# Overlapping the tail of the final fast output group with the third 512-column product, with a cap on how far weights are split ahead

A Trainium2 kernel in Tile, reviewed for correctness before it was run.

## The reference

~~~python
import math
import jax, jax.numpy as jnp
from jax import lax
import numpy as np
D_MODEL = 2048
BATCH = 1
SEQ = 256
DEPTH = 2
N_EVEN = (DEPTH + 1) // 2
N_ODD = DEPTH // 2
SSD_WIDTH = D_MODEL
SSD_HEAD_DIM = 64
SSD_HEADS = SSD_WIDTH // SSD_HEAD_DIM
SSD_GROUPS = 4
SSD_STATE = 128
SSD_CONV = 4
SSD_CHUNK = 256
SSD_CONV_DIM = SSD_WIDTH + 2 * SSD_GROUPS * SSD_STATE
ATT_HEADS = 16
ATT_HEAD_DIM = 128
ATT_WIDTH = ATT_HEADS * ATT_HEAD_DIM
MOBA_BLOCK = 256
MOBA_TOPK = 3
MOBA_Q_CHUNK = 64
ROPE_THETA = 500000.0
ROPE_DIM = ATT_HEAD_DIM // 4
_Z_END = SSD_WIDTH
_XBC_END = _Z_END + SSD_CONV_DIM
_DT_END = _XBC_END + SSD_HEADS
_Q_END = _DT_END + ATT_WIDTH
_K_END = _Q_END + ATT_WIDTH
_V_END = _K_END + ATT_WIDTH
IN0_WIDTH = _V_END + ATT_WIDTH
SPLITS0 = (_Z_END, _XBC_END, _DT_END, _Q_END, _K_END, _V_END)
MIX0_WIDTH = SSD_WIDTH + ATT_WIDTH
S5_WIDTH = D_MODEL
S5_GROUP = 16
S5_GROUPS = S5_WIDTH // S5_GROUP
S5_STATE = 64
S5_SCAN_CHUNK = 128
S5_C_STD = 0.5
DEEPNORM_ALPHA = (2 * DEPTH) ** 0.25
DEEPNORM_BETA = (8 * DEPTH) ** -0.25
LN_EPS = 1e-5
RMS_EPS = 1e-5
NEG_INF = -1e30
kernel_name = 'hybrid_ssd_moba_s5_deepnorm'
def layer_norm(x, g, b):
    xf = x.astype(jnp.float32)
    mu = jnp.mean(xf, axis=-1, keepdims=True)
    var = jnp.mean(jnp.square(xf - mu), axis=-1, keepdims=True)
    y = (xf - mu) * lax.rsqrt(var + LN_EPS) * g.astype(jnp.float32) + b.astype(jnp.float32)
    return y.astype(x.dtype)
def rms_norm(x, g):
    xf = x.astype(jnp.float32)
    return xf * lax.rsqrt(jnp.mean(jnp.square(xf), axis=-1, keepdims=True) + RMS_EPS) * g.astype(jnp.float32)
def causal_depthwise_conv(x, w, b):
    k = w.shape[0]
    y = lax.conv_general_dilated(x, w[:, None, :].astype(x.dtype), window_strides=(1,),
                                 padding=[(k - 1, 0)], dimension_numbers=('NWC', 'WIO', 'NWC'),
                                 feature_group_count=x.shape[-1])
    return y + b.astype(x.dtype)
def segsum(a):
    t = a.shape[-1]
    cs = jnp.cumsum(a, axis=-1)
    diff = cs[..., :, None] - cs[..., None, :]
    return jnp.where(jnp.tril(jnp.ones((t, t), dtype=bool)), diff, -jnp.inf)
def ssd_chunked_scan(x, a, b, c):
    bsz, s, h, p = x.shape
    g, n = b.shape[-2:]
    r = h // g
    pad = (-s) % SSD_CHUNK
    x = jnp.pad(x, ((0, 0), (0, pad), (0, 0), (0, 0)))
    a = jnp.pad(a, ((0, 0), (0, pad), (0, 0)))
    b = jnp.pad(b, ((0, 0), (0, pad), (0, 0), (0, 0)))
    c = jnp.pad(c, ((0, 0), (0, pad), (0, 0), (0, 0)))
    nc, l = (s + pad) // SSD_CHUNK, SSD_CHUNK
    x = x.reshape(bsz, nc, l, g, r, p)
    a = a.reshape(bsz, nc, l, g, r).transpose(0, 3, 4, 1, 2)
    b = b.reshape(bsz, nc, l, g, n)
    c = c.reshape(bsz, nc, l, g, n)
    a_cum = jnp.cumsum(a, axis=-1)
    decay = jnp.exp(segsum(a))
    cb = jnp.einsum('bclgn,bcsgn->bcgls', c, b)
    y_diag = jnp.einsum('bcgls,bgrcls,bcsgrp->bclgrp', cb, decay, x)
    decay_to_end = jnp.exp(a_cum[..., -1:] - a_cum)
    states = jnp.einsum('bclgn,bgrcl,bclgrp->bcgrpn', b, decay_to_end, x)
    states = jnp.concatenate([jnp.zeros_like(states[:, :1]), states], axis=1)
    chunk_decay = jnp.exp(segsum(jnp.pad(a_cum[..., -1], ((0, 0), (0, 0), (0, 0), (1, 0)))))
    states = jnp.einsum('bgrzc,bcgrpn->bzgrpn', chunk_decay, states)[:, :-1]
    y_off = jnp.einsum('bclgn,bcgrpn,bgrcl->bclgrp', c, states, jnp.exp(a_cum))
    y = (y_diag + y_off).reshape(bsz, nc * l, h, p)
    return y[:, :s]
def apply_partial_rotary(x, pos):
    half = ROPE_DIM // 2
    inv_freq = ROPE_THETA ** (-(jnp.arange(half, dtype=jnp.float32) * 2.0 / ROPE_DIM))
    ang = pos.astype(jnp.float32)[:, None] * inv_freq[None, :]
    cos = jnp.cos(ang)[None, :, None, :]
    sin = jnp.sin(ang)[None, :, None, :]
    xr = x[..., :ROPE_DIM].astype(jnp.float32)
    x1, x2 = xr[..., :half], xr[..., half:]
    rot = jnp.concatenate([x1 * cos - x2 * sin, x1 * sin + x2 * cos], axis=-1)
    return jnp.concatenate([rot.astype(x.dtype), x[..., ROPE_DIM:]], axis=-1)
def moba_attention(q, k, v):
    bsz, s, h, dh = q.shape
    s_pad = -(-s // MOBA_BLOCK) * MOBA_BLOCK
    padw = ((0, 0), (0, s_pad - s), (0, 0), (0, 0))
    q, k, v = jnp.pad(q, padw), jnp.pad(k, padw), jnp.pad(v, padw)
    nb = s_pad // MOBA_BLOCK
    n_sel = min(MOBA_TOPK, nb - 1)
    scale = dh ** -0.5
    kb = k.reshape(bsz, nb, MOBA_BLOCK, h, dh).transpose(0, 3, 1, 2, 4)
    vb = v.reshape(bsz, nb, MOBA_BLOCK, h, dh).transpose(0, 3, 1, 2, 4)
    k_mean = jnp.mean(kb.astype(jnp.float32), axis=3)
    b_ix = jnp.arange(bsz)[:, None, None]
    h_ix = jnp.arange(h)[None, None, :]
    blk_ids = jnp.arange(nb)
    def query_chunk(ci):
        start = ci * MOBA_Q_CHUNK
        blk = start // MOBA_BLOCK
        qc = lax.dynamic_slice_in_dim(q, start, MOBA_Q_CHUNK, axis=1).astype(jnp.float32)
        qpos = start + jnp.arange(MOBA_Q_CHUNK)
        blk_start = blk * MOBA_BLOCK
        k_own = lax.dynamic_slice_in_dim(k, blk_start, MOBA_BLOCK, axis=1).astype(jnp.float32)
        v_own = lax.dynamic_slice_in_dim(v, blk_start, MOBA_BLOCK, axis=1).astype(jnp.float32)
        kpos = blk_start + jnp.arange(MOBA_BLOCK)
        s_own = jnp.einsum('bqhd,bkhd->bqhk', qc, k_own) * scale
        causal = (kpos[None, :] <= qpos[:, None])[None, :, None, :]
        s_own = jnp.where(causal, s_own, NEG_INF)
        if n_sel == 0:
            p = jax.nn.softmax(s_own, axis=-1)
            return jnp.einsum('bqhk,bkhd->bqhd', p, v_own).astype(q.dtype)
        gate = jnp.einsum('bqhd,bhnd->bqhn', qc, k_mean)
        gate = jnp.where((blk_ids < blk)[None, None, None, :], gate, NEG_INF)
        _, top_i = lax.top_k(gate, n_sel)
        valid = jnp.arange(n_sel) < blk
        scores = []
        for r in range(n_sel):
            k_r = kb[b_ix, h_ix, top_i[..., r]].astype(jnp.float32)
            s_r = jnp.einsum('bqhd,bqhkd->bqhk', qc, k_r) * scale
            scores.append(jnp.where(valid[r], s_r, NEG_INF))
        scores.append(s_own)
        p = jax.nn.softmax(jnp.concatenate(scores, axis=-1), axis=-1)
        out = jnp.einsum('bqhk,bkhd->bqhd', p[..., n_sel * MOBA_BLOCK:], v_own)
        for r in range(n_sel):
            v_r = vb[b_ix, h_ix, top_i[..., r]].astype(jnp.float32)
            out = out + jnp.einsum('bqhk,bqhkd->bqhd', p[..., r * MOBA_BLOCK:(r + 1) * MOBA_BLOCK], v_r)
        return out.astype(q.dtype)
    out = lax.map(query_chunk, jnp.arange(s_pad // MOBA_Q_CHUNK))
    out = out.transpose(1, 0, 2, 3, 4).reshape(bsz, s_pad, h, dh)
    return out[:, :s]
def ssd_moba_mixer(x, w_in, conv_w, conv_b, dt_bias, a_log, d_skip, norm_g, w_out):
    bsz, s, _ = x.shape
    f32 = jnp.float32
    z, xbc, dt, q, k, v, gate = jnp.split(x @ w_in, SPLITS0, axis=-1)
    xbc = jax.nn.silu(causal_depthwise_conv(xbc, conv_w, conv_b))
    xs, bm, cm = jnp.split(xbc, (SSD_WIDTH, SSD_WIDTH + SSD_GROUPS * SSD_STATE), axis=-1)
    dt = jax.nn.softplus(dt.astype(f32) + dt_bias.astype(f32))
    a = -jnp.exp(a_log.astype(f32))
    xh = xs.astype(f32).reshape(bsz, s, SSD_HEADS, SSD_HEAD_DIM)
    y = ssd_chunked_scan(xh * dt[..., None], dt * a,
                         bm.astype(f32).reshape(bsz, s, SSD_GROUPS, SSD_STATE),
                         cm.astype(f32).reshape(bsz, s, SSD_GROUPS, SSD_STATE))
    y = (y + d_skip.astype(f32)[:, None] * xh).reshape(bsz, s, SSD_WIDTH)
    y_a = rms_norm(y * jax.nn.silu(z.astype(f32)), norm_g).astype(x.dtype)
    pos = jnp.arange(s)
    q = apply_partial_rotary(q.reshape(bsz, s, ATT_HEADS, ATT_HEAD_DIM), pos)
    k = apply_partial_rotary(k.reshape(bsz, s, ATT_HEADS, ATT_HEAD_DIM), pos)
    v = v.reshape(bsz, s, ATT_HEADS, ATT_HEAD_DIM)
    y_b = moba_attention(q, k, v).reshape(bsz, s, ATT_WIDTH) * jax.nn.silu(gate)
    return jnp.concatenate([y_a, y_b], axis=-1) @ w_out
def _linear_recurrence(e1, e2):
    a1, b1 = e1
    a2, b2 = e2
    return a1 * a2, a2 * b1 + b2
def s5_ssm(u, lam_re, lam_im, log_dt, b_re, b_im, c_re, c_im, d_skip):
    bsz, s, w = u.shape
    f32 = jnp.float32
    lam = lax.complex(lam_re.astype(f32), lam_im.astype(f32))
    dt = jnp.exp(log_dt.astype(f32))[:, None]
    lam_bar = jnp.exp(lam * dt)
    b_bar = ((lam_bar - 1.0) / lam)[..., None] * lax.complex(b_re.astype(f32), b_im.astype(f32))
    c_mat = lax.complex(c_re.astype(f32), c_im.astype(f32))
    nch = s // S5_SCAN_CHUNK
    ug = u.astype(f32).reshape(bsz, nch, S5_SCAN_CHUNK, S5_GROUPS, S5_GROUP).transpose(1, 0, 2, 3, 4)
    def step(h, u_blk):
        bu = jnp.einsum('gnm,blgm->blgn', b_bar, u_blk.astype(jnp.complex64))
        bu = bu.at[:, 0].add(lam_bar * h)
        a = jnp.broadcast_to(lam_bar, bu.shape)
        _, hs = lax.associative_scan(_linear_recurrence, (a, bu), axis=1)
        y = jnp.einsum('gmn,blgn->blgm', c_mat, hs).real
        return hs[:, -1], y
    h0 = jnp.zeros((bsz, S5_GROUPS, S5_STATE), jnp.complex64)
    _, ys = lax.scan(step, h0, ug)
    y = ys.transpose(1, 0, 2, 3, 4).reshape(bsz, s, w)
    return (y + d_skip.astype(f32) * u.astype(f32)).astype(u.dtype)
def s5_mixer(x, w_in, lam_re, lam_im, log_dt, b_re, b_im, c_re, c_im, d_skip, w_glu, w_out):
    u, gate = jnp.split(x @ w_in, 2, axis=-1)
    y = jax.nn.gelu(s5_ssm(u, lam_re, lam_im, log_dt, b_re, b_im, c_re, c_im, d_skip))
    ga, gb = jnp.split(y @ w_glu, 2, axis=-1)
    y = ga * jax.nn.sigmoid(gb)
    return (y * jax.nn.silu(gate)) @ w_out
def setup_inputs(seed: int = 0) -> dict:
    key = jax.random.key(seed)
    ks = jax.random.split(key, 24)
    f32 = jnp.float32
    def nrm(k, shape, std):
        return jax.random.normal(k, shape, f32) * std
    x = nrm(ks[0], (BATCH, SEQ, D_MODEL), 1.0)
    in0_w = nrm(ks[1], (N_EVEN, D_MODEL, IN0_WIDTH), D_MODEL ** -0.5)
    conv_w = nrm(ks[2], (N_EVEN, SSD_CONV, SSD_CONV_DIM), SSD_CONV ** -0.5)
    conv_b = nrm(ks[3], (N_EVEN, SSD_CONV_DIM), 0.01)
    dt0 = jnp.exp(jax.random.uniform(ks[4], (N_EVEN, SSD_HEADS), f32, math.log(1e-3), math.log(1e-1)))
    dt_bias = dt0 + jnp.log(-jnp.expm1(-dt0))
    a_log = jnp.log(jax.random.uniform(ks[5], (N_EVEN, SSD_HEADS), f32, 1.0, 16.0))
    ssd_d = 1.0 + nrm(ks[6], (N_EVEN, SSD_HEADS), 0.1)
    ssd_norm_g = 1.0 + nrm(ks[7], (N_EVEN, SSD_WIDTH), 0.02)
    out0_w = nrm(ks[8], (N_EVEN, MIX0_WIDTH, D_MODEL), DEEPNORM_BETA * MIX0_WIDTH ** -0.5)
    in1_w = nrm(ks[9], (N_ODD, D_MODEL, 2 * S5_WIDTH), D_MODEL ** -0.5)
    s5_lam_re = -0.5 + nrm(ks[10], (N_ODD, S5_GROUPS, S5_STATE), 0.01)
    s5_lam_im = math.pi * jnp.arange(S5_STATE, dtype=f32) + nrm(ks[11], (N_ODD, S5_GROUPS, S5_STATE), 0.01)
    s5_log_dt = jax.random.uniform(ks[12], (N_ODD, S5_GROUPS), f32, math.log(1e-3), math.log(1e-1))
    s5_b_re = nrm(ks[13], (N_ODD, S5_GROUPS, S5_STATE, S5_GROUP), (2 * S5_GROUP) ** -0.5)
    s5_b_im = nrm(ks[14], (N_ODD, S5_GROUPS, S5_STATE, S5_GROUP), (2 * S5_GROUP) ** -0.5)
    s5_c_re = nrm(ks[15], (N_ODD, S5_GROUPS, S5_GROUP, S5_STATE), S5_C_STD)
    s5_c_im = nrm(ks[16], (N_ODD, S5_GROUPS, S5_GROUP, S5_STATE), S5_C_STD)
    s5_d = nrm(ks[17], (N_ODD, S5_WIDTH), 1.0)
    glu_w = nrm(ks[18], (N_ODD, S5_WIDTH, 2 * S5_WIDTH), S5_WIDTH ** -0.5)
    out1_w = nrm(ks[19], (N_ODD, S5_WIDTH, D_MODEL), DEEPNORM_BETA * S5_WIDTH ** -0.5)
    ln_g = 1.0 + nrm(ks[20], (DEPTH, D_MODEL), 0.02)
    ln_b = nrm(ks[21], (DEPTH, D_MODEL), 0.02)
    return {'x': x, 'in0_w': in0_w, 'conv_w': conv_w, 'conv_b': conv_b, 'dt_bias': dt_bias,
            'a_log': a_log, 'ssd_d': ssd_d, 'ssd_norm_g': ssd_norm_g, 'out0_w': out0_w,
            'in1_w': in1_w, 's5_lam_re': s5_lam_re, 's5_lam_im': s5_lam_im, 's5_log_dt': s5_log_dt,
            's5_b_re': s5_b_re, 's5_b_im': s5_b_im, 's5_c_re': s5_c_re, 's5_c_im': s5_c_im,
            's5_d': s5_d, 'glu_w': glu_w, 'out1_w': out1_w, 'ln_g': ln_g, 'ln_b': ln_b}
def reference(x, in0_w, conv_w, conv_b, dt_bias, a_log, ssd_d, ssd_norm_g, out0_w,
              in1_w, s5_lam_re, s5_lam_im, s5_log_dt, s5_b_re, s5_b_im, s5_c_re, s5_c_im,
              s5_d, glu_w, out1_w, ln_g, ln_b):
    for layer in range(DEPTH):
        i = layer // 2
        if layer % 2 == 0:
            h = ssd_moba_mixer(x, in0_w[i], conv_w[i], conv_b[i], dt_bias[i], a_log[i],
                               ssd_d[i], ssd_norm_g[i], out0_w[i])
        else:
            h = s5_mixer(x, in1_w[i], s5_lam_re[i], s5_lam_im[i], s5_log_dt[i], s5_b_re[i],
                         s5_b_im[i], s5_c_re[i], s5_c_im[i], s5_d[i], glu_w[i], out1_w[i])
        x = layer_norm(DEEPNORM_ALPHA * x + h, ln_g[layer], ln_b[layer])
    return x
_drawn_inputs = setup_inputs
def setup_inputs(seed=0):
    import zlib
    import numpy as np
    out = dict(_drawn_inputs(seed))
    spreads = {}
    factors = {'conv_b': 8.0,
     'ssd_d': 2.685,
     'ssd_norm_g': 8.0,
     's5_lam_re': 8.0,
     's5_b_re': 3.141,
     's5_b_im': 3.16,
     's5_c_re': 3.181,
     's5_c_im': 3.121}
    for name, (base, spread) in spreads.items():
        noise = np.random.default_rng([zlib.crc32(name.encode()), seed]).standard_normal(out[name].shape)
        drawn = base * np.exp(spread * noise) if base else spread * noise
        out[name] = __import__('jax').numpy.asarray(drawn.astype(out[name].dtype))
    for name, factor in factors.items():
        out[name] = (out[name] * factor).astype(out[name].dtype)
    return out
~~~

## The kernel before

This version passed the check below.

Parts that the change does not touch are left out, as marked.

~~~python
import math
from collections import deque
from contextlib import ExitStack
import numpy as np
import concourse.bass as bass
from concourse import mybir
F32 = mybir.dt.float32
F32R = mybir.dt.float32r
AF = mybir.ActivationFunctionType
OP = mybir.AluOpType
PSUM = bass.MemoryType.PSUM
DRAM = bass.MemoryType.DRAM
P = 128
S = 256
D = 2048
KT = D // P
UK = 2
CU = KT // UK
ALPHA = 4.0 ** 0.25
NKEEP = 6
FAST = [2, 3]
STEPS = [0, 1, 4, 2, 5, 6, 3, 7]
NR = 4
# ... lines 24 to 26 left out
FIRST = 3
EPS = 1e-5
NEG = -1e30
SCALE = 128.0 ** -0.5
MAGIC = 12582912.0
# ... lines 32 to 34 left out
PI_LIM = 3.1415925
SLOT = np.array([[8 * (q // 4) + 4 * (q % 2) + 2 * ((q // 2 % 2) ^ h) + q // 2 % 2 for q in range(64)] for h in range(2)])
DUP = np.concatenate([SLOT[:, 4 * b : 4 * b + 4].reshape(-1) for b in range(16)])
GORDER = [16 * h + p + 8 * i for h in range(8) for p in range(8) for i in range(2)]
CONST = {}
PARAM = {}
# ... lines 41 to 46 left out
NCONST = _fields(CONST, [("ident", 128), ("causal", 256), ("tril", 128), ("smask", 4),
                         ("kmask", 16), ("sgn", 2), ("rope", 256)])
NPARAM = _fields(PARAM, [("convw", 96), ("convb", 24), ("normg", 16), ("ln0g", 16), ("ln0b", 16),
# ... lines 50 to 81 left out
def _layout(inp):
# ... lines 83 to 95 left out
    for h in range(4):
        cols += [(_chunk if i == 2 else _chunk4)(m[:, 512 * h : 512 * h + 512]) for i, m in enumerate((q, k, v, g))]
    a["wi0"] = np.concatenate(cols, 0)
    w = f["out0_w"][0].reshape(32, P, D)
# ... lines 100 to 105 left out
    w = np.stack([gw[:, :512].reshape(D, 2, 256), gw[:, 2048:2560].reshape(D, 2, 256)], 2)
    first = [0, 1, 2, 3, 4, 5, 8, 9, 10, 11, 12, 13, 6, 7, 14, 15]
    w = _chunk(w.reshape(D, 1024))
    blocks = [_blocks(gw[:, 512 * g : 512 * g + 512], gw[:, 2048 + 512 * g : 2560 + 512 * g], STEPS) for g in (1, 2, 3)]
    a["wglu"] = np.concatenate([w[first]] + blocks, 0)
    w = f["out1_w"][0]
    a["wo1"] = np.concatenate([_blocks(w[:, :512], w[:, 512:1024], STEPS2), _chunk(w[:, 1024:])], 0)
# ... lines 113 to 132 left out
    a["s5p"] = np.stack([two(f["s5_lam_re"][0]), two(f["s5_lam_im"][0]), two(f["s5_log_dt"][0][:, None])], 1)
    d = f["s5_d"][0].reshape(128, 16)[GORDER].reshape(64, 2, 16, 1).copy()
    d[1::2] = d[1::2, ::-1].copy()
    put("s5d", np.broadcast_to(d, (64, 2, 16, 4)).reshape(64, P).T)
    a["params"] = pr
# ... lines 138 to 145 left out
def trunk(tc, io, out):
    nc = tc.nc
    V, A, G, T = nc.vector, nc.scalar, nc.gpsimd, nc.tensor
# ... lines 149 to 152 left out
    with ExitStack() as top:
        enter = top.enter_context
        cst = enter(tc.tile_pool(name="cst", bufs=1))
        slot = enter(tc.tile_pool(name="slot", bufs=1))
        st = enter(tc.tile_pool(name="st", bufs=4))
        main = enter(tc.tile_pool(name="main", bufs=1, space=PSUM))
        dram = enter(tc.tile_pool(name="dram", bufs=1, space=DRAM))
        ct = cst.tile([P, NCONST], F32, name="consts")
        pt = cst.tile([P, NPARAM], F32, name="params")
# ... lines 162 to 168 left out
        def aux():
            return auxp.tile([P, 512], F32, tag="aux", name=nm("aux"))
        def big(tag, shape, dt=F32):
            return slot.tile(shape, dt, tag=tag, name=nm(tag))
        units = []
        for name in ("wi0", "wo0", "wi1", "wglu", "wo1"):
            units += [io[name][i] for i in range(io[name].shape[0])]
        ready = {}
        special = {}
        nsplit = [0]
        early = {}
        splits = {}
        keep = [None, range(0)]
        lastraw = [None]
        lastmm = [None]
# ... lines 184 to 195 left out
        def split_high(n, raw, wh):
            with inline(A):
                ins = A.activation(wh, raw, AF.Copy)
            if A in line:
                line[A] = ins
            return ins
        def split(n, raw, wh, wl, high=None):
            high = high or split_high(n, raw, wh)
            with inline(V):
                low = V.tensor_tensor(wl, raw, wh.bitcast(F32), op=OP.subtract)
            if V in line:
                line[V] = low
            splits[n] = (high, low)
            ready[n] = (wh, wl)
            nsplit[0] += 1
        def split_to(i):
            while nsplit[0] <= min(i, len(units) - 1):
                n = nsplit[0]
                if n in early:
                    early.pop(n)()
                if n in special:
                    special.pop(n)(n)
                    continue
                raw = st.tile([P, UK, 512], F32, tag="raw", name=nm("raw"))
                if n == 0:
                    wh = st.tile([P, UK, 512], F32R, tag="wh", name=nm("wh"))
                    wl = st.tile([P, UK, 512], F32R, tag="wl", name=nm("wl"))
                    for k in range(UK):
                        chained(nc.sync, nc.sync.dma_start, raw[:, k, :], units[n][:, k * 512 : k * 512 + 512])
                    for k in range(UK):
                        xpart(k)
                        chained(A, A.activation, wh[:, k, :], raw[:, k, :], AF.Copy)
                        chained(V, V.tensor_tensor, wl[:, k, :], raw[:, k, :], wh[:, k, :].bitcast(F32), op=OP.subtract)
                    ready[n] = (wh, wl)
                    nsplit[0] += 1
                    continue
                if n == FIRST + 1:
                    for e in (nc.sync, A, V):
                        line.pop(e, None)
                f = chained if nc.sync in line else lambda e, f, *a: f(*a)
                lastraw[0] = f(nc.sync, nc.sync.dma_start, raw.rearrange("p k n -> p (k n)"), units[n])
                at = room.get(n, n)
                pool, th, tl = (keep[0], f"wh{at % 8}", f"wl{at % 8}") if at in keep[1] else (st, "wh", "wl")
                wh = pool.tile([P, UK, 512], F32R, tag=th, name=nm("wh"))
                wl = pool.tile([P, UK, 512], F32R, tag=tl, name=nm("wl"))
# ... lines 241 to 244 left out
        unit = [0]
        turnno = [0]
        def run(job):
            with ExitStack() as pin:
                for ins in splits.get(min(unit[0] + 2, nsplit[0] - 1), ()):
                    pin.enter_context(tc.issue_after(ins.ins))
                job()
        def pump(left):
            n = -(-len(jobs) // max(left, 1))
            for _ in range(n):
                run(jobs.popleft())
            if back:
                goal[1] += len(back) / max(goal[0] - unit[0], 1)
            while back and goal[1] >= 1.0:
                run(back.popleft())
                goal[1] -= 1.0
        def drain():
            while jobs:
                run(jobs.popleft())
        def finish():
            while back:
                run(back.popleft())
            goal[1] = 0.0
        def banks():
            turnno[0] += 1
            return [main.tile([P, 512], F32, tag=f"m{turnno[0] % 2}{o}", name=nm("main")) for o in range(2)]
        def xmm(ps, o, wpair, j, hk, start, stop, cs=slice(0, 2 * S), acc=None):
            (xh, xl), k = hk
            wh, wl = wpair
            sl = slice(o * P, o * P + P)
            for i, (l, r) in enumerate(((xh, wh), (xh, wl), (xl, wh))):
                end = T.matmul((ps[o] if acc is None else acc)[:, cs], l[:, k, sl], r[:, j, cs], start=start and i == 0, stop=stop and i == 2,
                         skip_group_check=True)
# ... lines 278 to 288 left out
        def product_pairs(hl, wide=None):
            ps = wide or banks()
            nu = CU if wide else CU // 2
            for u in range(nu):
                split_to(unit[0] + 3)
                wpair = ready.pop(unit[0])
                if not wide:
                    wpair = [quads(t) for t in wpair]
                nj, last = 2 if wide else 4, u == nu - 1
                steps = [(j, o) for j in range(nj) for o in range(len(ps))]
                if last:
                    steps = [(j, o) for o in range(len(ps)) for j in range(nj)]
                with inline(T):
                    for part in ([steps[:nj], steps[nj:]] if last else [steps]):
# ... lines 303 to 310 left out
        def wmm(ps, u, nu, hl, wpair, late=None):
# ... lines 312 to 316 left out
            for terms in ((0, 2), (1,)) if late else ((0, 1, 2),):
                if late and terms == (1,):
                    late()
                for j, o in steps:
                    first, end = u == 0 and j == 0, u == nu - 1 and j == UK - 1
                    (xh, xl), k = hl(u * UK + j)
                    sl = slice(o * P, o * P + P)
                    for i in terms:
                        l, r = ((wh, xh), (wh, xl), (wl, xh))[i]
                        T.matmul(pv[o // 2][:, o % 2, :], l[:, j, sl], r[:, k, :],
                                 start=first and i == 0 and o % 2 == 0, stop=end and i == 2 and o % 2 == 1,
                                 skip_group_check=True)
        def product(kind, hl, nu=CU, prelude=None, late=None):
            ps = banks()
            for u in range(nu):
                if prelude:
                    prelude(u)
                split_to(unit[0] + 3)
                wpair = ready.pop(unit[0])
                if kind == "w":
# ... lines 337 to 345 left out
        def product_pair(hl, halfway, between, after):
            pss = [banks(), banks()]
            for lo, hi in ((0, CU - 2), (CU - 2, CU)):
                for n, ps in enumerate(pss):
                    for u in range(lo, hi):
                        if u == 2 and n == 0:
                            halfway()
                        split_to(unit[0] + 3)
                        wpair = ready.pop(unit[0])
                        for j in range(UK):
                            for o in range(2):
                                xmm(ps, o, wpair, j, hl(u * UK + j), u == 0 and j == 0, u == CU - 1 and j == UK - 1)
                        unit[0] += 1
                        pump(hi - 1 - u)
                    if hi == CU:
                        after(ps, n)
                if lo == 0:
                    between()
        def product_apart(hl, nu, nk, after, mid=None, spare=None):
            ps = banks()
            for u in range(nu - nk):
                split_to(min(unit[0] + 3 + u, unit[0] + nu - u + 3))
                wpair = ready.pop(unit[0])
                for j in range(UK):
# ... lines 370 to 375 left out
            for o in range(2):
                parted = 2 if spare and o == 1 else 0
                for i in range(nk - parted):
                    split_to(min(base + i + 3, base + nk + 3))
                    u = nu - nk + i
                    with ExitStack() as pin:
# ... lines 382 to 406 left out
        idle = cst.tile([P, 64], F32R, name="idle")
# ... lines 408 to 416 left out
        wb = [dram.tile([P, 1792], F32, name=f"wb{b}") for b in range(16)]
        qd = dram.tile([4, P, P], F32, name="qd")
        rho = cst.tile([P, 64], F32, name="rho")
        mr0 = cst.tile([P, 2, 4], F32, name="mr0")
        mr1 = cst.tile([P, 2, 4], F32, name="mr1")
        st0 = cst.tile([P, 2, 4, 6], F32, name="st0")
        st1 = cst.tile([P, 2, 5, 6], F32, name="st1")
        ax = enter(ExitStack())
        auxp = ax.enter_context(tc.tile_pool(name="auxp", bufs=4, space=PSUM))
        with ExitStack() as l0:
            wk = l0.enter_context(tc.tile_pool(name="wk", bufs=1))
            pp = l0.enter_context(tc.tile_pool(name="pp", bufs=1))
            def a4(shape, dt=F32):
                return wk.tile(shape, dt, tag="a4", bufs=6, name=nm("a4"))
            def b3(shape):
                return wk.tile(shape, F32, tag="b3", bufs=4, name=nm("b3"))
            def c2(shape):
                return wk.tile(shape, F32, tag="c2", bufs=3, name=nm("c2"))
# ... lines 435 to 460 left out
            def dt_mm():
                wdt = a4([P, KT, 32])
                nc.sync.dma_start(wdt, io["wdt"])
                wdp = wk.tile([P, KT, 64], F32R, tag="a4", bufs=6, name="wdp")
# ... lines 465 to 470 left out
            cumd = dram.tile([32, S], F32, name="cumd")
            dts = wk.tile([P, 2, 32], F32, name="dts")
            cums = wk.tile([P, 2, 32], F32, name="cums")
            cf0 = big("CF", [P, 2, 4096])
            def dt_jobs():
# ... lines 476 to 498 left out
                def soft4():
# ... lines 500 to 503 left out
                    ea = wk.tile([32, 1], F32, name="ea")
# ... lines 505 to 570 left out
            lam = pp.tile([P, 2, 128, 3], F32, name="lam")
            wri = pp.tile([P, 2, 128], F32, name="wri")
            phi = pp.tile([P, 2, 64], F32, name="phi")
# ... lines 574 to 683 left out
            def block_jobs(b):
# ... lines 685 to 690 left out
                def loads():
                    bc = h["bc"] = pp.tile([P, 4, 8, 16], F32, tag="bc", name=nm("bc"))
                    nc.sync.dma_start(bc.rearrange("p a g m -> p (a g m)"), io["s5bc"][b].rearrange("p a g m -> p (a g m)"))
                    bt = h["bt"] = pp.tile([P, 2, 4, 64], F32, tag="bt", bufs=2, name=nm("bt"))
                    nc.sync.dma_start(bt.rearrange("p r a n -> p (r a n)"), io["s5bt"][b])
                    lt = h["lt"] = pp.tile([P, 4, 2, 64], F32, tag="lt", bufs=2, name=nm("lt"))
# ... lines 697 to 700 left out
                def wides():
                    bc = h["bc"]
                    bb = h["bb"] = pp.tile([P, 8, 16, 4], F32, tag="bb", bufs=2, name=nm("bb"))
                    tm = pp.tile([P, 2, 8, 16], F32, tag="tm", name=nm("tm"))
# ... lines 705 to 709 left out
                def fcs():
                    bc = h["bc"]
                    ft = h["ft"] = pp.tile([P, 8, 16, 4], F32, tag="ft", bufs=2, name=nm("ft"))
                    tm = pp.tile([P, 8, 16, 3], F32, tag="tm", name=nm("tm"))
# ... lines 714 to 719 left out
                def ets():
                    bt, lt = h["bt"], h["lt"]
                    et = pp.tile([P, 4, 2, 64], F32, tag="et", name=nm("et"))
                    te = pp.tile([P, 4, 2, 64], F32, tag="te", name=nm("te"))
# ... lines 724 to 742 left out
                def mts():
                    pk = hk["pk"].rearrange("p (a m t) -> p a m t", m=16, t=4)
                    dc = PR("s5d")[:, 4 * b - 4 : 4 * b + 4].unsqueeze(2).to_broadcast([P, 8, 16])
                    dd = pp.tile([P, 8, 16], F32, tag="tm", name=nm("dd"))
                    om = hk["om"] = pp.tile([P, 8, 16, 4], F32, tag="om", name=nm("om"))
# ... lines 748 to 786 left out
            ssq = wk.tile([P, S], F32, name="ssq")
            ones = wk.tile([P, P], F32, name="ones")
# ... lines 789 to 884 left out
            def attn_jobs(g, qT, kT, v, sg):
                for hp in range(2):
                    hold = {}
                    def score(i, hp=hp, hold=hold):
                        def go():
                            h = 2 * hp + i
                            if i == 0:
                                hold["sn"] = b3([P, 2, 384])
                                hold["mx"] = wk.tile([P, 4], F32, tag="mx", bufs=2, name=nm("mx"))
                                hold["sm"] = wk.tile([P, 4], F32, tag="sm", bufs=2, name=nm("sm"))
# ... lines 895 to 1002 left out
        with ExitStack() as lt:
            tp = lt.enter_context(tc.tile_pool(name="tp", bufs=1))
            keep[0], keep[1] = tp, range(unit[0] + 2 * CU - NKEEP, unit[0] + 2 * CU)
            jobs.append(lambda ps=ps: res0(tp.tile([P, 2, 512], F32, tag="xr", name="xr2"), ps, 2, (0, 1)))
# ... lines 1007 to 1020 left out
            def shifted(t, f0, engine=A):
                px = tail[t, f0]
                vt = tail[t, f0] = tp.tile([P, 4, P], F32, tag="vt", bufs=2, name=nm("vt"))
# ... lines 1024 to 1035 left out
            def sums(ps, t):
                xr = tp.tile([P, 2, 512], F32, tag="xr", name=nm("xr"))
# ... lines 1038 to 1115 left out
        with ExitStack() as l1:
            wk = l1.enter_context(tc.tile_pool(name="wk1", bufs=2))
            scan = l1.enter_context(ExitStack())
            scanps = l1.enter_context(ExitStack())
            ws = scan.enter_context(tc.tile_pool(name="ws", bufs=2))
            sp = scanps.enter_context(tc.tile_pool(name="sp", bufs=1, space=PSUM))
            turnps = [lambda j: sp.tile([P, 2, 512], F32, tag=("dec", "enc")[j % 2], name=nm("turn"))[:, 0, :]]
            def w1(tag, shape, bufs=2, dt=F32):
                pool = ws if tag in ("ut", "um", "wt", "rt", "ys") else wk
                return pool.tile(shape, dt, tag=tag, bufs=bufs, name=nm(tag))
            ud = [dram.tile([32, 64, 64], F32, name=f"ud{j}") for j in range(4)]
            yd = [dram.tile([32, 64, 64], F32, name=f"yd{j}") for j in range(4)]
# ... lines 1128 to 1130 left out
            def u_first(ps):
                def go():
                    px = sp.tile([P, 2, 512], F32, tag="enc", name=nm("turn"))
# ... lines 1134 to 1168 left out
            def ssm(b):
# ... lines 1170 to 1182 left out
                def enc():
                    px = d["x"] = sp.tile([P, 2, 512], F32, tag="enc", name=nm("enc"))
# ... lines 1185 to 1215 left out
                def dec():
                    wt, u, gt = d["w"], um[b // 2], d["g"]
                    py = d["y"] = sp.tile([P, 2, 512], F32, tag="dec", name=nm("dec"))
# ... lines 1219 to 1272 left out
            def residual(j):
# ... lines 1274 to 1279 left out
                def part(r, op):
                    xv = x1[:, :, sl]
                    return lambda: V.tensor_tensor(xv, xv, d[r].unsqueeze(1).to_broadcast([P, 2, 512]), op=op)
                return [load, part(0, OP.mult), part(1, OP.add)]
            sg1 = wk.tile([P, 2, D], F32, tag="sg1", bufs=1, name="sg1")
            for j in range(8):
                if j == 0:
                    jobs.append(u_first(first1))
                elif j < 4:
                    def half(ps, i, j=j):
# ... lines 1290 to 1292 left out
                    for i in range(2):
                        ps = product_pairs(x1pair)
                        jobs.append(lambda ps=ps, i=i, f=half: f(ps, i))
                else:
                    ps = product("x", x1hl)
                    jobs.append(lambda ps=ps, j=j: [A.activation(sg1[:, t, 512 * j - 2048 : 512 * j - 1536], ps[t], AF.Silu) for t in range(2)])
                if j == 0:
                    back.extend([lambda fs=fs: [f() for f in fs] for t, fs in sorted(steps.items())])
                    goal[0] = unit[0] + 7*CU+10
            def y5hl(k):
                return (y5["h"], y5["l"]), k
# ... lines 1304 to 1312 left out
            def glu_jobs(ps, j):
                d = {}
                def gate():
# ... lines 1316 to 1321 left out
                    V.tensor_tensor(t1, t1, sg1[:, :, 256 * j : 256 * j + 256], op=OP.mult)
                jobs.extend([gate, rest, rest, lambda: turned_in(2 * j, [d["t"][:, o, :] for o in range(2)])])
            def y2hl(k):
                return (y2h, y2l), k
            NF = len(FAST)
            more = {}
            def new_forms():
                return more["fa"].tile([P, 2, NF, 2, 2, P], F32R, tag="forms", name=nm("forms"))
            def scanned():
# ... lines 1331 to 1333 left out
                more["p"] = l1.enter_context(tc.tile_pool(name="gp", bufs=1, space=PSUM))
                set0 = more["s"] = 1 - turnno[0] % 2
                turnps[0] = lambda j: main.tile([P, 512], F32, tag=f"m{1 - set0}{1 - j % 2}" if j else f"m{set0}1", name=nm("turn"))
                more["fa"] = l1.enter_context(tc.tile_pool(name="fa", bufs=1))
                more["f"] = new_forms()
                more["x"] = l1.enter_context(tc.tile_pool(name="fx", bufs=1))
                jobs.extend(form_jobs((y5["h"], y5["l"]), FAST, [more["f"][:, m] for m in range(2)]))
            def form_jobs(src, pairs, dst):
                h = {}
                def whole():
                    h["x"] = more["x"].tile([P, NF, 2, 2, P], F32, tag="fsum", name=nm("fsum"))
# ... lines 1345 to 1358 left out
                return [whole, sums, parts]
            product_pair(y5hl, lambda: jobs.extend([f for i in range(NR) for f in residual(i)]), scanned, glu_jobs)
            forms, fx, gp, set0 = more["f"], more["x"], more["p"], more["s"]
            def fast_unit(raws, second):
                def go(n):
                    raw = st.tile([P, UK, 512], F32, tag="raw", name=nm("raw"))
                    lastraw[0] = nc.sync.dma_start(raw.rearrange("p k n -> p (k n)"), units[n])
                    if not second:
                        wh, wl = (st.tile([P, UK, 512], F32R, tag=t, name=nm(t)) for t in ("wh", "wl"))
# ... lines 1368 to 1370 left out
                    wh, wl = (fx.tile([P, 1, 512], F32R, tag=t, bufs=2, name=nm(t)) for t in ("bh", "bl"))
                    ra = raws[0]
                    ta, tb = (fx.tile([P, 2, 512], F32, tag="mix", bufs=2, name=nm("mix")) for _ in range(2))
                    V.tensor_tensor(ta, ra, raw[:, 1:2, :].to_broadcast([P, 2, 512]), op=OP.subtract)
                    V.tensor_tensor(tb[:, 0, :], ta[:, 1, :], ra[:, 0, :], op=OP.add)
                    V.tensor_tensor(tb[:, 1, :], raw[:, 0, :], tb[:, 0, :], op=OP.subtract)
# ... lines 1377 to 1379 left out
                    for t, pool, bufs in ((ta, fx, 2), (tb, st, 4)):
                        th, tl = (pool.tile([P, UK, 512], F32R, tag=tag, bufs=bufs, name=nm(tag)) for tag in ("wh", "wl"))
                        high = A.activation(th, t, AF.Copy)
                        low = V.tensor_tensor(tl, t, th.bitcast(F32), op=OP.subtract)
                        got.append((th, tl))
                    splits[n] = (high, low)
                    ready[n] = got
                    nsplit[0] += 1
                return go
            tags = {"x": f"m{set0}0", "1": f"m{set0}1", "5": "g3", "6": f"m{1 - set0}0", "7": f"m{1 - set0}1", "2": "g0", "3": "g1", "4": "g2"}
            def glu_group(g, extra=()):
                ps, extra = {}, deque(extra)
# ... lines 1392 to 1398 left out
                kinds = [k in fast_pairs for k in order]
                f1 = max(i for i in range(CU) if kinds[i])
                def mm(name, x, w, last):
                    start = name not in ps
                    if start:
                        ps[name] = (main if tags[name][0] == "m" else gp).tile([P, 512], F32, tag=tags[name], name=nm("main" if tags[name][0] == "m" else "more"))
                    (xh, xl), (wh, wl) = x, w
                    for i, (l, r) in enumerate(((xh, wh), (xh, wl), (xl, wh))):
                        lastmm[0] = T.matmul(ps[name], l, r, start=start and i == 0, stop=last and i == 2, skip_group_check=True)
                def act(k, t):
# ... lines 1409 to 1412 left out
                def tile(tag):
                    return w1(tag, [P, 2, 256]).rearrange("p a n -> p (a n)")
                def middle():
                    t["1"], t["3"] = tile("p1"), tile("gt")
                    A.activation(t["1"], ps["1"], AF.Copy)
                    t["2"] = tile("p1")
                def middle1():
                    V.tensor_tensor(t["2"], ps["6"], t["1"], op=OP.add)
                    V.tensor_tensor(t["3"], t["2"], ps["5"], op=OP.subtract)
                def middle2():
                    t["4"] = tile("gt")
                    V.tensor_tensor(t["2"], t["2"], ps["7"], op=OP.add)
# ... lines 1425 to 1432 left out
                def gate(o):
                    def go():
                        y, s = t["12"[o]], t["34"[o]]
                        V.tensor_tensor(s, s, sg1[:, o, 512 * g : 512 * g + 512], op=OP.mult)
                        V.tensor_tensor(y, y, s, op=OP.mult)
                    return go
                def joins():
                    d = {}
                    def copy():
                        d["a"] = fx.tile([P, 2, 512], F32, tag="mix", bufs=2, name=nm("mix"))
                        A.activation(d["a"][:, 0, :], ps["1"], AF.Copy)
                    def first():
                        d["b"] = tile("gt")
                        V.tensor_tensor(d["a"][:, 1, :], ps["6"], d["a"][:, 0, :], op=OP.add)
                        V.tensor_tensor(d["b"], ps["7"], d["a"][:, 1, :], op=OP.add)
                    def second():
                        for o, add in enumerate((d["a"], d["b"].unsqueeze(1).to_broadcast([P, 2, 512]))):
                            dst = x1[:, o, 0:1024].rearrange("p (a n) -> p a n", a=2)
                            V.scalar_tensor_tensor(dst, dst, ALPHA, add, op0=OP.mult, op1=OP.add)
                        dst = x1[:, :, 512:1024]
                        V.tensor_tensor(dst, dst, ps["5"].unsqueeze(1).to_broadcast([P, 2, 512]), op=OP.subtract)
                    return copy, first, second
                def last_sums():
                    todo = [("x", 1, 1), ("3", 0, 1), ("2", 0, 0), ("4", 1, 0)]
                    for name, o, j in todo:
                        dst = x1[:, o, 512 * j : 512 * j + 512]
                        V.tensor_tensor(dst, dst, ps[name], op=OP.add)
                    for name, o, j in todo:
                        V.bn_stats(st1[:, o, j, :], x1[:, o, 512 * j : 512 * j + 512])
                if tail:
                    middle, middle1, middle2 = joins()
                def half(i):
                    return lambda: turned_in(4 * g + 2 * i, [t["12"[o]][:, 256 * i : 256 * i + 256] for o in range(2)])
                def plain(i, x, unit_parts):
                    for name, k, w in unit_parts:
                        mm(name, x[k, int(name in "4x")], w, i == CU - 1 and count[name] == 1)
                        count[name] += 1
                def used(i, k):
                    unit[0] += 1
                    if extra:
                        run(extra.popleft())
                    pump(2 * (CU - 1 - i) + 1 - k)
                for i, (pair, fast) in enumerate(zip(order, kinds)):
                    split_to(unit[0] + 3)
                    x = {(k, o): act(2 * pair + k, o) for k in range(2) for o in range(2)}
                    count = dict.fromkeys("x324", 0)
                    if fast:
# ... lines 1480 to 1487 left out
                        used(i, 0)
                        split_to(unit[0] + 3)
                    else:
                        a = ready.pop(unit[0])
                        pa = [(name, int(name in "3x"), sub(a, int(name in "3x"))) for name in "x324"]
                        if i < CU - 1:
                            plain(i, x, pa)
                            used(i, 0)
                            split_to(unit[0] + 3)
                            b = ready.pop(unit[0])
                        else:
                            b = ready.pop(unit[0] + 1)
                        pb = [(name, 1 - int(name in "3x"), sub(b, int(name in "3x"))) for name in "x324"]
                        if i < CU - 1:
                            plain(i, x, pb)
                        else:
                            plain(i, x, [p for two in zip(pa, pb) for p in two])
                            used(i, 0)
                            split_to(unit[0] + 3)
                    if i == f1:
                        middle()
                        run(middle1)
                        run(middle2)
                    used(i, 1)
                if tail:
                    last_sums()
                    return
                end()
                jobs.extend([gate(0), gate(1), half(0), rest, half(1)])
            base = unit[0]
            for g in (1, 2, 3, 4):
                for i, pair in enumerate(STEPS2 if g == 4 else STEPS):
                    raws = [None]
                    for k in range(2):
                        if pair in (FAST2 if g == 4 else FAST):
                            special[base + 16 * g - 16 + 2 * i + k] = fast_unit(raws, k)
            for g in (1, 2, 3):
                if g == 3:
                    whole, sums, parts = form_jobs((y2h, y2l), FAST2, None)
                glu_group(g, [rest] * 4 + [whole, rest, sums] if g == 3 else ())
            more["f2"] = new_forms()
            jobs.append(lambda: parts([more["f2"][:, m] for m in range(2)]))
            glu_group(4)
        with ExitStack() as l2:
            tp = l2.enter_context(tc.tile_pool(name="tp2", bufs=1))
            tpp = l2.enter_context(tc.tile_pool(name="tpp", bufs=1, space=PSUM))
            keep[0], keep[1] = tp, range(unit[0] + CU, unit[0] + 2 * CU)
            gb1 = big("AB", [P, 2, D])
            nc.gpsimd.dma_start(gb1[:, 0, :], lnrow(2))
            nc.gpsimd.dma_start(gb1[:, 1, :], lnrow(3))
            def res1(ps, j, t):
                dst = x1[:, t, 512 * j : 512 * j + 512]
                V.scalar_tensor_tensor(dst, dst, ALPHA, ps[t], op0=OP.mult, op1=OP.add)
                V.bn_stats(st1[:, t, j, :], dst)
            ps = product("x", y2hl, prelude=lambda u: split_to(unit[0] + 3 + u))
            for t in range(2):
                jobs.append(lambda ps=ps, t=t: res1(ps, 2, t))
            def whole(t):
                mr = mr1[:, t]
                def first():
                    res1(ps_t[t], 3, t)
                    norm_stats(st1[:, :, 0:4, :], mr1, t)()
                    V.scalar_tensor_tensor(mr[:, 3:4], mr[:, 0:1], -1.0, mr[:, 2:3], op0=OP.mult, op1=OP.mult)
                def piece(i):
                    def go():
                        sl = slice(576 * i, min(576 * i + 576, D))
                        xv = x1[:, t, sl]
                        if i == 3:
                            A.activation(xv, xv, AF.Identity, bias=mr[:, 3:4], scale=mr[:, 2:3])
                            G.tensor_tensor(xv, xv, gb1[:, 0, sl], op=OP.mult)
                            G.tensor_tensor(xv, xv, gb1[:, 1, sl], op=OP.add)
                        else:
# ... lines 1560 to 1562 left out
                    return go
                return [first] + [piece(i) for i in (3, 0, 1, 2)]
            NB = 360
            NV = (640, 304, 384)
            xg = tp.tile([P, 2, NB], F32, name="xg")
            gn = tp.tile([P, 2, NB], F32, name="gn")
            def scaled_row(i):
                def go():
                    sl = slice(NB * i, NB * i + NB)
                    A.activation(gn[:, i, :], gb1[:, 0, sl], AF.Copy, scale=-1.0)
                    V.tensor_tensor(xg[:, i, :], x1[:, 1, sl], gb1[:, 0, sl], op=OP.mult)
                return go
            def last():
# ... lines 1576 to 1578 left out
                def then(f, *args, **kw):
                    with ExitStack() as pin:
                        if chain:
                            pin.enter_context(tc.issue_after(chain[-1].ins))
                        chain.append(f(*args, **kw))
                pf = [tpp.tile([P, 512], F32, name=f"tail{i}")[:, 0:NB] for i in range(2)]
                for i in range(2):
                    T.matmul(pf[i], ident, xg[:, i, :], start=True, stop=False)
                low, high = x1[:, t, 1536 : 1536 + S], x1[:, t, 1536 + S :]
                then(V.scalar_tensor_tensor, x1[:, t, 1536:], x1[:, t, 1536:], ALPHA, ps_t[t][t], op0=OP.mult, op1=OP.add)
                then(V.bn_stats, st1[:, t, 3, :], low)
                then(V.tensor_tensor, high, high, ps_t[t][2][:, S:], op=OP.add)
                then(V.bn_stats, st1[:, t, 4, :], high)
                then(V.bn_aggr, mr[:, 0:2], st1[:, t, :, :].rearrange("p a b -> p (a b)"))
                then(V.tensor_scalar, mr[:, 2:3], mr[:, 1:2], EPS, None, op0=OP.add)
                dg = tp.tile([P, 2, P], F32, name="dg")
                first = A.activation(dg[:, 0, :], ident, AF.Copy, scale=mr[:, 0:1])
                with tc.issue_after(first.ins):
                    root = A.activation(mr[:, 3:4], mr[:, 2:3], AF.Sqrt)
                with tc.issue_after(root.ins):
                    A.activation(dg[:, 1, :], ident, AF.Copy, scale=mr[:, 3:4])
                sls = [slice(2 * NB + sum(NV[:i]), 2 * NB + sum(NV[: i + 1])) for i in range(len(NV))]
                def centre(i):
                    xv = x1[:, t, sls[i]]
                    then(V.scalar_tensor_tensor, xv, xv, mr[:, 0:1], gb1[:, 0, sls[i]], op0=OP.subtract, op1=OP.mult)
                def rescale(i):
                    xv = x1[:, t, sls[i]]
                    then(V.scalar_tensor_tensor, xv, xv, mr[:, 2:3], gb1[:, 1, sls[i]], op0=OP.mult, op1=OP.add)
                    nc.sync.dma_start(out[t * P : t * P + P, sls[i]], xv)
# ... lines 1608 to 1613 left out
                rescale(0)
                for i in range(1, len(NV)):
                    centre(i)
                    rescale(i)
                for i in range(2):
                    sl = slice(NB * i, NB * i + NB)
                    A.activation(x1[:, t, sl], pf[i], AF.Copy, scale=mr[:, 2:3])
                    nc.scalar.dma_start(out[t * P : t * P + P, sl], x1[:, t, sl])
            ps_t = {}
            def after1(ps, t):
                ps_t[t] = ps
                if t == 0:
                    jobs.extend(whole(0) + [scaled_row(0), scaled_row(1)])
                else:
                    jobs.append(last)
            product_apart(y2hl, CU, CU, after1, spare=lambda: tpp.tile([P, 512], F32, name="part"))
            drain()
def kernel(**inputs):
# ... lines 1632 to 1636 left out
    for name, a in _layout(inputs).items():
        arrays[f"in_{name}"] = np.ascontiguousarray(a)
        io[name] = nc.dram_tensor(f"in_{name}", a.shape, mybir.dt.from_np(a.dtype), kind="ExternalInput").ap()
    out = nc.dram_tensor("out_x", (S, D), F32, kind="ExternalOutput").ap()
# ... lines 1641 to 1645 left out
~~~

## The change

The last fast group used to finish all its residual sums and statistics on the Vector engine before the third column block of the output projection was traced. The change turns those sums into seven jobs, and `pump` spreads them between the weight units of the third product, so that TensorE need not stop for them. The third product moves into the scope where the group's PSUM pool is still open. A `cap` stops weight splitting from running into the units whose tiles belong to the next scope's pool, and the keep range is shifted to match.

~~~diff
--- before.py
+++ after.py
@@ -207,10 +207,11 @@
                 line[V] = low
             splits[n] = (high, low)
             ready[n] = (wh, wl)
             nsplit[0] += 1
+        cap = [len(units)]
         def split_to(i):
-            while nsplit[0] <= min(i, len(units) - 1):
+            while nsplit[0] <= min(i, len(units) - 1, cap[0]):
                 n = nsplit[0]
                 if n in early:
                     early.pop(n)()
                 if n in special:
@@ -1444,24 +1445,26 @@
                     def first():
                         d["b"] = tile("gt")
                         V.tensor_tensor(d["a"][:, 1, :], ps["6"], d["a"][:, 0, :], op=OP.add)
                         V.tensor_tensor(d["b"], ps["7"], d["a"][:, 1, :], op=OP.add)
-                    def second():
-                        for o, add in enumerate((d["a"], d["b"].unsqueeze(1).to_broadcast([P, 2, 512]))):
-                            dst = x1[:, o, 0:1024].rearrange("p (a n) -> p a n", a=2)
-                            V.scalar_tensor_tensor(dst, dst, ALPHA, add, op0=OP.mult, op1=OP.add)
+                    def more_alpha(o):
+                        add = d["b"].unsqueeze(1).to_broadcast([P, 2, 512]) if o else d["a"]
+                        dst = x1[:, o, 0:1024].rearrange("p (a n) -> p a n", a=2)
+                        return lambda: V.scalar_tensor_tensor(dst, dst, ALPHA, add, op0=OP.mult, op1=OP.add)
+                    def fifth():
                         dst = x1[:, :, 512:1024]
                         V.tensor_tensor(dst, dst, ps["5"].unsqueeze(1).to_broadcast([P, 2, 512]), op=OP.subtract)
-                    return copy, first, second
-                def last_sums():
-                    todo = [("x", 1, 1), ("3", 0, 1), ("2", 0, 0), ("4", 1, 0)]
-                    for name, o, j in todo:
-                        dst = x1[:, o, 512 * j : 512 * j + 512]
-                        V.tensor_tensor(dst, dst, ps[name], op=OP.add)
-                    for name, o, j in todo:
-                        V.bn_stats(st1[:, o, j, :], x1[:, o, 512 * j : 512 * j + 512])
+                    def whole_sum(name, o, j):
+                        def go():
+                            dst = x1[:, o, 512 * j : 512 * j + 512]
+                            V.tensor_tensor(dst, dst, ps[name], op=OP.add)
+                            V.bn_stats(st1[:, o, j, :], dst)
+                        return go
+                    def later():
+                        return [more_alpha(1), more_alpha(0), fifth] + [whole_sum(*a) for a in (("x", 1, 1), ("3", 0, 1), ("2", 0, 0), ("4", 1, 0))]
+                    return copy, first, rest, later
                 if tail:
-                    middle, middle1, middle2 = joins()
+                    middle, middle1, middle2, later = joins()
                 def half(i):
                     return lambda: turned_in(4 * g + 2 * i, [t["12"[o]][:, 256 * i : 256 * i + 256] for o in range(2)])
                 def plain(i, x, unit_parts):
                     for name, k, w in unit_parts:
@@ -1509,9 +1512,9 @@
                         run(middle1)
                         run(middle2)
                     used(i, 1)
                 if tail:
-                    last_sums()
+                    jobs.extend(later())
                     return
                 end()
                 jobs.extend([gate(0), gate(1), half(0), rest, half(1)])
             base = unit[0]
@@ -1527,22 +1530,25 @@
                 glu_group(g, [rest] * 4 + [whole, rest, sums] if g == 3 else ())
             more["f2"] = new_forms()
             jobs.append(lambda: parts([more["f2"][:, m] for m in range(2)]))
             glu_group(4)
+            cap[0] = unit[0] + CU - 1
+            turnno[0] = 1 - set0
+            third = product("x", y2hl)
+            cap[0] = len(units)
         with ExitStack() as l2:
             tp = l2.enter_context(tc.tile_pool(name="tp2", bufs=1))
             tpp = l2.enter_context(tc.tile_pool(name="tpp", bufs=1, space=PSUM))
-            keep[0], keep[1] = tp, range(unit[0] + CU, unit[0] + 2 * CU)
+            keep[0], keep[1] = tp, range(unit[0], unit[0] + CU)
             gb1 = big("AB", [P, 2, D])
             nc.gpsimd.dma_start(gb1[:, 0, :], lnrow(2))
             nc.gpsimd.dma_start(gb1[:, 1, :], lnrow(3))
             def res1(ps, j, t):
                 dst = x1[:, t, 512 * j : 512 * j + 512]
                 V.scalar_tensor_tensor(dst, dst, ALPHA, ps[t], op0=OP.mult, op1=OP.add)
                 V.bn_stats(st1[:, t, j, :], dst)
-            ps = product("x", y2hl, prelude=lambda u: split_to(unit[0] + 3 + u))
             for t in range(2):
-                jobs.append(lambda ps=ps, t=t: res1(ps, 2, t))
+                jobs.append(lambda t=t: res1(third, 2, t))
             def whole(t):
                 mr = mr1[:, t]
                 def first():
                     res1(ps_t[t], 3, t)
~~~

## The check

The check is the build for the chip, then a run in the instruction-level simulator with its race detector on. The run must end, and the outputs must be finite and agree with the reference within bounds. The ways it can end:

A. it passes
B. a data race: two accesses to the same memory (SBUF, PSUM or DRAM) that nothing orders, a PSUM bank conflict among them
C. a semaphore race: a wait that different increments can meet, or an increment or clear that is not ordered with a wait and can change what the wait sees
D. deadlock or hang: instructions wait on each other for ever, whether the build finds the cycle, the simulator stops, or the run times out
E. NaN or inf turns up in an output or on the way
F. wrong values: finite, but they differ from the reference by more than the check allows
G. a read of memory that was never written or still holds another tile's data, or an access out of bounds
H. the build refuses the kernel: no space, an operand or instruction that the hardware rules do not allow, or a check of the builder such as low-precision accumulation
I. the chip stops the program with an error

## The review, before the run

**PSUM banks, the riskiest place.** The group's tags include `"x": f"m{set0}0"`, `"1": f"m{set0}1"`, `"6": f"m{1 - set0}0"` and `"7": f"m{1 - set0}1"`. By the time the third product starts, `copy` has read "1" and `first` has read "6" and "7". The "x" tile is unread until `whole_sum("x", 1, 1)`, which is now a queued job.

The new code sets `turnno[0] = 1 - set0` and calls `product`, which calls `banks()`. That function increments before it forms the tag `m{turnno[0] % 2}{o}`.
- With set0 = 0, turnno goes from 1 to 2, so the tags are m00 and m01.
- With set0 = 1, turnno goes from 0 to 1, so the tags are m10 and m11.

Either way the product gets `m{set0}0` and `m{set0}1`. The first is the bank of the unread "x"; the drained pair is `m{1 - set0}`. The assignment does not even alter the parity, since `set0` was defined as `1 - turnno[0] % 2`. `main` has bufs=1, so the product's first write to `ps[0]` must wait until `whole_sum("x")` has read the old tile. Before the change, `last_sums()` was traced ahead of the product, so this wait was harmless.

**Can the "x" sum run without the product moving?** Let b be the third product's first unit. Seven jobs over eight units give one job per `pump`, assuming the elided part of `product` pumps like its siblings:
- `more_alpha(1)` after b
- `more_alpha(0)` after b+1
- `fifth` after b+2
- `whole_sum("x")` after b+3

`run` pins every job behind the splits of `min(unit[0] + 2, nsplit[0] - 1)`. With `split_to(unit[0] + 3)` these are the splits of b+3, b+4, b+5 and b+6.

The weight tiles `wh` and `wl` come from `st`, which has bufs=4. Units b to b+3 fill the four slots. The split of b+4 therefore needs unit b's tiles released, which needs all of b's matmuls, including those into `ps[0]`. The cycle is:
1. The matmul of b into `ps[0]` waits for the "x" bank.
2. The bank waits for `whole_sum("x")`, pinned behind the split of b+6.
3. That split waits for a weight slot, which only earlier product units can free.
4. Those units also accumulate into `ps[0]`.

The data path closes the same loop without the last pin. `whole_sum("x")` updates `x1[:, 1, 512:1024]` after `fifth`, and `fifth` is pinned behind b+5 and also follows `more_alpha(0)`, pinned behind b+4. Pumping before the unit increment would shift each pin by one unit and leave the cycle. Reordering cannot help, because the pins are explicit edges and the slots are exhausted.

**Weight cap and keep range.** `cap[0] = unit[0] + CU - 1` is the last unit of the third product. The following `range(unit[0], unit[0] + CU)` is the fourth product's eight units, with eight distinct tags modulo 8. Safe.

**Other PSUM tiles.** "2", "3", "4" and "5" live in `gp`, and all seven jobs are popped by the seventh pump, inside `l1`. Safe if reached.

**SBUF temporaries.** `d["a"]` (tag mix) and `d["b"]` (tag gt) live longer, but no fast unit after f1 asks for another mix tile. Safe.

**Numerics.** Each x1 slice still receives alpha, joins, "5" (columns 512 to 1023 only) and its own sum before `bn_stats`, and the `st1` indices are unchanged. Safe.

**Races.** Tile orders all of these accesses, and there are no manual semaphores. A shared bank shows up as a wait, not a collision.

Least trust: `turnno[0] = 1 - set0` followed by `product("x", y2hl)`.

Chances: A 9, B 1, C 1, D 84, E 0.5, F 1.5, G 1, H 2, I 0.

Forecast: D.

## The result

The version deadlocked.

~~~text
DeadlockException: Deadlock detected!
Tile main_2137_12781 (needed by I-12789, InstMatmult from kernel.py::277) is waiting for a slot of tag 'm00' of pool 'main' (bufs=1); all of that tag's slots are held by main_2068_12446.
Tile wh_2143_12804 (needed by I-12806, InstActivation from kernel.py::198) is waiting for a slot of tag 'wh' of pool 'st' (bufs=4); all of that tag's slots are held by wh_2127_12736, wh_2132_12747, wh_2135_12777, wh_2140_12785.
Tile raw_2157_12941 (needed by I-12942, InstDMACopy from kernel.py::236) is waiting for a slot of tag 'raw' of pool 'st' (bufs=4); all of that tag's slots are held by raw_2142_12802, raw_2145_12821, raw_2148_12840, raw_2151_12860.
If the tiles on a line above must be live at the same time, raise bufs= for their tag or give some of them another tag.
  line 1647, in kernel: with _tile.TileContext(nc, schedule_with_timeline_sim=True) as tc:
~~~

## The repair

A later version passed the same check. Against the failing version:

~~~diff
--- before.py
+++ after.py
@@ -1526,19 +1526,19 @@
                             special[base + 16 * g - 16 + 2 * i + k] = fast_unit(raws, k)
             for g in (1, 2, 3):
                 if g == 3:
                     whole, sums, parts = form_jobs((y2h, y2l), FAST2, None)
                 glu_group(g, [rest] * 4 + [whole, rest, sums] if g == 3 else ())
             more["f2"] = new_forms()
             jobs.append(lambda: parts([more["f2"][:, m] for m in range(2)]))
             glu_group(4)
             cap[0] = unit[0] + CU - 1
-            turnno[0] = 1 - set0
+            turnno[0] = set0
             third = product("x", y2hl)
             cap[0] = len(units)
         with ExitStack() as l2:
             tp = l2.enter_context(tc.tile_pool(name="tp2", bufs=1))
             tpp = l2.enter_context(tc.tile_pool(name="tpp", bufs=1, space=PSUM))
             keep[0], keep[1] = tp, range(unit[0], unit[0] + CU)
             gb1 = big("AB", [P, 2, D])
             nc.gpsimd.dma_start(gb1[:, 0, :], lnrow(2))
             nc.gpsimd.dma_start(gb1[:, 1, :], lnrow(3))
~~~

## Why

**Code order.** `glu_group(4)` comes first. Its accumulator "x" has tag `f"m{set0}0"` and is named "main". The third product comes next. `banks()` makes its pair with `tag=f"m{turnno[0] % 2}{o}"`, also named "main". The holder `main_2068_12446` is therefore the older tile and the waiter `main_2137_12781` the younger.

**Why they share a bank.** `turnno[0] = 1 - set0` is followed by the increment in `banks()`, so the tag number is `(2 - set0) % 2`, which equals set0. The product takes "x"'s bank and "1"'s bank. The tool's 'm00' puts set0 at 0. Turned tiles are named "turn" and never take m00 when set0 is 0, so the "main" holder is group four's "x".

**Why "x" is not released.** Its only reader is `whole_sum("x", 1, 1)`, now the fourth of seven queued jobs. Earlier, `last_sums()` was called directly before the product, outside `run`, so no pin tied it to the product's splits. Now `run` places each job after the splits of unit `min(unit[0] + 2, nsplit[0] - 1)`. Let b be the product's first unit, and assume its pump follows the sibling form, since those lines are left out. The Vector instructions of the first four jobs are then held behind the splits of b+3, b+4, b+5 and b+6.

**Which units the tool names.** Each ordinary split takes three consecutive names: raw, wh, wl.
- Group four's last `split_to(unit[0] + 3)` runs at unit b-1 and reaches b+2.
- The banks then take 2137 and 2138.
- The product's first split, of b+3, takes 2139 to 2141.
- The wh holders 2127, 2132, 2135 and 2140 are thus units b to b+3.
- The waiter wh_2143 is b+4.

**The cycle.**
1. The matmul of b into `ps[0]` waits for m00.
2. m00 waits for `whole_sum("x")`.
3. That sum waits for the split of b+6. It also waits through `x1` on `fifth` and `more_alpha(0)`, pinned behind b+5 and b+4.
4. The split of b+4 needs a `wh` slot, and all four belong to units whose matmuls into `ps[0]` have not run.

The raw line is a consequence. Raws 2142, 2145, 2148 and 2151 belong to b+4 through b+7, whose splits cannot proceed. By the same count raw_2157 is the next product's first load.

**The repair.** `turnno[0] = set0` is its only changed line. After the increment the tags are `m{1 - set0}0` and `m{1 - set0}1`, the banks of "6" and "7". Their reader is `first`, run as `middle1` at `i == f1`, inside group four and before the product. The product can now start, weight slots come free, the later splits run, and so do the pinned sums. `product_apart` takes `m{set0}` next, after the "x" sum has been queued and run. The edge is removed, so this is a cure, and the repaired version passed with the job list, the pins and the cap unchanged.

`cap` and the `keep` range have no part in the fault. Moving the sums into jobs made it possible; the parity made it happen. The tool's advice to raise `bufs` for m00 finds no room: the four m banks and g0 to g3, at one bank each, already fill eight. That was not run.

**Not settled.** The product's pump line, `nm` and `room` are left out. A version with the wrong parity and the sums queued as jobs but unpinned was not run. On the printed lines nothing would then keep `whole_sum` behind the product.

## On a chip

The builder found the cycle while it scheduled, so no program was produced and nothing could run on a chip. The cycle is real in the code: the Trainium skill's "Debugging Trainium Hangs" lists an unsatisfiable set of dependencies or semaphore waits as a cause of a kernel-level hang, so the same waits carried into a program would never finish (not run).

## The review in hindsight

The review was right. The deciding step was to evaluate `banks()` with its increment for both values of set0, instead of reading `turnno[0] = 1 - set0` as a choice of the other pair: "Either way the product gets `m{set0}0` and `m{set0}1`."

A shared bank alone would have been only a wait. The review turned it into a cycle by putting unit numbers on the pins in `run` and on the four `wh` slots. It predicted that "The split of b+4 therefore needs unit b's tiles released", and the tool's wh line fits that exactly, with b to b+3 holding and b+4 waiting.

It also said openly that the product's pump line was assumed to match its siblings, and checked that a shift of one unit left the cycle in place. No real flaw shows.

## What to carry to other kernels

When the last read of a PSUM tile moves from straight-line code into a deferred job, find the next tile that takes the same tag and check that this read does not depend on that tile's user. Evaluate a rotating tag with real numbers, including any increment inside the helper that hands out the bank. Ordering edges such as `issue_after` count as dependencies: follow them through the pool that feeds the instruction that the job is pinned behind, because four weight slots held by stalled matmuls closed the loop here.
